# A change to a kernel

A Trainium2 kernel in raw Bass. Each change is traced through the code before it is run; then its result is given, and at the end why.

## The inputs

From the reference program:

~~~python
D_MODEL = 1024
BATCH = 1
SEQ = 512
DEPTH = 2
N_MIXERS = 2
N_GDN_LAYERS = (DEPTH + 1) // 2
N_DIFF_LAYERS = DEPTH // 2
GDN_HEADS = 8
GDN_DK = 128
GDN_DV = 128
GDN_QK = GDN_HEADS * GDN_DK
GDN_V = GDN_HEADS * GDN_DV
GDN_CONV = 4
GDN_CHUNK = 64
GDN_IN = 2 * GDN_QK + 2 * GDN_V + 2 * GDN_HEADS
DIFF_HEADS = 8
DIFF_HD = D_MODEL // (2 * DIFF_HEADS)
DIFF_IN = 3 * D_MODEL
DIFF_Q_BLOCK = 128
ROPE_THETA = 10000.0
FFN_HIDDEN = 2816
FFN_CONV = 3
DEEPNORM_ALPHA = (2.0 * DEPTH) ** 0.25
DEEPNORM_BETA = (8.0 * DEPTH) ** -0.25
LN_EPS = 1e-5
RMS_EPS = 1e-6
kernel_name = "hybrid_gdn_diffattn_convffn_deepnorm"
_drawn_inputs = setup_inputs
def setup_inputs(seed: int = 0) -> dict:
    key = jax.random.key(seed)
    ks = jax.random.split(key, 24)
    f32 = jnp.float32
    nrm = lambda k, shape, s: jax.random.normal(k, shape, f32) * s
    x = jax.random.normal(ks[0], (BATCH, SEQ, D_MODEL), f32)
    offset = jax.random.randint(ks[1], (BATCH, 1), 0, 4096, dtype=jnp.int32)
    positions = offset + jnp.arange(SEQ, dtype=jnp.int32)[None, :]
    ng, nd = N_GDN_LAYERS, N_DIFF_LAYERS
    conv_ch = 2 * GDN_QK + GDN_V
    dt = jnp.exp(jax.random.uniform(ks[2], (ng, GDN_HEADS), f32, math.log(1e-3), math.log(1e-1)))
    return {
        "x": x,
        "positions": positions,
        "gdn_w_in": nrm(ks[3], (ng, D_MODEL, GDN_IN), D_MODEL ** -0.5),
        "gdn_conv_w": nrm(ks[4], (ng, GDN_CONV, conv_ch), GDN_CONV ** -0.5),
        "gdn_a_log": jnp.log(jax.random.uniform(ks[5], (ng, GDN_HEADS), f32, 1.0, 16.0)),
        "gdn_dt_bias": dt + jnp.log(-jnp.expm1(-dt)),
        "gdn_norm_w": 1.0 + nrm(ks[6], (ng, GDN_DV), 0.02),
        "gdn_w_out": nrm(ks[7], (ng, GDN_V, D_MODEL), GDN_V ** -0.5 * DEEPNORM_BETA),
        "diff_w_in": nrm(ks[8], (nd, D_MODEL, DIFF_IN), D_MODEL ** -0.5),
        "diff_lam_q1": nrm(ks[9], (nd, DIFF_HD), 0.1),
        "diff_lam_k1": nrm(ks[10], (nd, DIFF_HD), 0.1),
        "diff_lam_q2": nrm(ks[11], (nd, DIFF_HD), 0.1),
        "diff_lam_k2": nrm(ks[12], (nd, DIFF_HD), 0.1),
        "diff_subln_w": 1.0 + nrm(ks[13], (nd, 2 * DIFF_HD), 0.02),
        "diff_w_out": nrm(ks[14], (nd, D_MODEL, D_MODEL), D_MODEL ** -0.5 * DEEPNORM_BETA),
        "ffn_w_up": nrm(ks[15], (DEPTH, D_MODEL, 2 * FFN_HIDDEN), D_MODEL ** -0.5),
        "ffn_conv_w": nrm(ks[16], (DEPTH, FFN_CONV, 2 * FFN_HIDDEN), FFN_CONV ** -0.5),
        "ffn_conv_b": nrm(ks[17], (DEPTH, 2 * FFN_HIDDEN), 0.01),
        "ffn_w_down": nrm(ks[18], (DEPTH, FFN_HIDDEN, D_MODEL), FFN_HIDDEN ** -0.5 * DEEPNORM_BETA),
        "ln_mix_g": 1.0 + nrm(ks[19], (DEPTH, D_MODEL), 0.02),
        "ln_mix_b": nrm(ks[20], (DEPTH, D_MODEL), 0.01),
        "ln_ffn_g": 1.0 + nrm(ks[21], (DEPTH, D_MODEL), 0.02),
        "ln_ffn_b": nrm(ks[22], (DEPTH, D_MODEL), 0.01),
    }
def setup_inputs(seed=0):
    import zlib
    import numpy as np
    out = dict(_drawn_inputs(seed))
    spreads = {}
    factors = {'gdn_norm_w': 24.165,
     'diff_lam_q1': 34.724,
     'diff_lam_k1': 50.096,
     'diff_lam_k2': 33.04,
     'diff_subln_w': 24.876,
     'ffn_conv_b': 8.0,
     'ln_mix_b': 3.1,
     'ln_ffn_b': 3.054,
     'diff_lam_q2': 8.0}
    for name, (base, spread) in spreads.items():
        noise = np.random.default_rng([zlib.crc32(name.encode()), seed]).standard_normal(out[name].shape)
        drawn = base * np.exp(spread * noise) if base else spread * noise
        out[name] = __import__('jax').numpy.asarray(drawn.astype(out[name].dtype))
    for name, factor in factors.items():
        out[name] = (out[name] * factor).astype(out[name].dtype)
    return out
~~~

## The kernel

This version passes the check below. Parts that the changes do not touch are left out, as marked.

~~~python
from contextlib import ExitStack
import itertools
import math
import numpy as np
import concourse.bass as bass
from concourse import mybir
F32 = mybir.dt.float32
F32R = mybir.dt.float32r
BF16 = mybir.dt.bfloat16
I32 = mybir.dt.int32
ALU = mybir.AluOpType
ACT = mybir.ActivationFunctionType
AX = mybir.AxisListType
ds = bass.ds
P = 128
T = 512
NT = T // P
D = 1024
KT = D // P
# ... lines 20 to 23 left out
JT = FFN // P
# ... lines 25 to 33 left out
RAW = 2
# ... lines 35 to 54 left out
C_GDN_OUT = C_GDN_IN + 4 * HEADS
C_UP = [C_GDN_OUT + HEADS, 0]
C_DOWN = [C_UP[0] + 2 * JT, 0]
C_V = C_DOWN[0] + JT
C_QK = C_V + KT
C_ATT_OUT = C_QK + 2 * HEADS
# ... lines 61 to 64 left out
T_UP = [T_GDN_IN + 4 * HEADS, 0]
T_QK = T_UP[0] + 2 * JT
T_UP[1] = T_QK + 2 * HEADS
BOTH = (0, 1)
def numbered(keys):
    return {k: i + 1 for i, k in enumerate(keys)}, len(keys)
# ... lines 71 to 78 left out
PE_AT, PE_N = numbered(["kk", "qk", "kt", "lt", "bc"] + levels(["tt", "vt"], inside=("tt",))
                       + ["v0", "w", "S0", "v1", "S1", "v2", "S2", "v3", "o", "ms"])
DVE_AT, DVE_N = numbered(["L", "Lb", "Lc", "R", *SOLVE, "T0", "A", "Rw", "P8", "kd", "T8", "P16", "T16", "P32", "Rv", "T32",
                          "P64", "TT64", "S0", "S1", "S2"])
O_AT, O_N = numbered(["o1", "og", "hi", "lo"])
ACT_AT, ACT_N = numbered(["LT", *[f"TT{s}" for s in LEVELS], "v0", "w", "v1", "v2", "v3", "sq", "ln", "rms"])
DEC_AT, DEC_N = numbered(["DD", "DT", "er"])
POOL_AT, POOL_N = numbered(["qd", "mA"])
ORDER = (3, 0, 1, 2)
IA, IA_N = numbered(["q tap", "q silu", "q sq", "q hi", "k tap", "k silu", "k sq", "k hi", "q ln", "q exp", "k ln",
                     "k exp"])
ID, ID_N = numbered(["q1", "q2", "q lo", "k1", "k2", "k lo", "q norm", "k norm"])
VA, VA_N = numbered(["tap", "silu"])
VD, VD_N = numbered(["1", "2"])
# ... lines 93 to 102 left out
def build(nc, a):
    ctx = ExitStack()
    with ctx:
        def sb(name, shape, dt=F32):
            return ctx.enter_context(nc.sbuf_tensor(name, shape, dt))
        def sem(name):
            return ctx.enter_context(nc.semaphore(name))
# ... lines 110 to 123 left out
        sin = sb("sin", [P, T])
        ident = sb("ident", [P, P])
        upto = sb("upto", [P, P])
        after = sb("after", [P, P])
        level = sb("level", [P, len(LEVELS) + 1, P])
        same = sb("same", [P, P])
# ... lines 130 to 136 left out
        swap = sb("swap", [P, P])
# ... lines 138 to 148 left out
        small = sb("small", [P, 16])
# ... lines 150 to 182 left out
        PB, ROW, KD, ER, DT, DD, LT, TM, TT, RW, RV, QD = (pair(n, i) for i, n in enumerate(
# ... lines 184 to 187 left out
        qk_raw = [place("uh", i, f"qk_raw{i}", [P, T]) for i in range(2)]
        rope1 = [place("uh", 2 + i, f"rope1{i}", [P, T]) for i in range(2)]
        rope2 = [place("uh", 4 + i, f"rope2{i}", [P, T]) for i in range(2)]
        qr = place("uh", 6, "qr", [P, T])
        kr = place("uh", 8, "kr", [P, T])
# ... lines 193 to 216 left out
        bank = [ctx.enter_context(nc.psum_tensor(f"bank{i}", [P, T], F32)) for i in range(8)]
        def X(e, i):
            return bank[2 + 3 * e + i]
        raw_loaded = [sem(f"raw_loaded{i}") for i in range(RAW)]
        hi_ready, lo_ready, chunk_done = sem("hi_ready"), sem("lo_ready"), sem("chunk_done")
        bank_read = [sem("bank_read0"), sem("bank_read1")]
        x_loaded = [sem(f"x_loaded{i}") for i in range(NT)]
        params_loaded, rope_loaded, stored = sem("params_loaded"), sem("rope_loaded"), sem("stored")
        wab_loaded, wab_zero, gb_loaded = sem("wab_loaded"), sem("wab_zero"), sem("gb_loaded")
        pick_ready = sem("pick_ready")
        heads_loaded, taps_loaded, lam_loaded = sem("heads_loaded"), sem("taps_loaded"), sem("lam_loaded")
        taps_turned, taps_ready = sem("taps_turned"), sem("taps_ready")
        rows_stored, row_loaded = sem("rows_stored"), [sem("row_loaded0"), sem("row_loaded1")]
        masks_ready, eps_ready = sem("masks_ready"), sem("eps_ready")
        place_ready = sem("place_ready")
        o_dve, diff_act = sem("o_dve"), sem("diff_act")
        turned = sem("turned")
        x_split = sem("x_split")
        x_hi_ready = sem("x_hi_ready")
        vec_turned, vec_ready = sem("vec_turned"), sem("vec_ready")
        ab_psum, ab_dve, ab_act = sem("ab_psum"), sem("ab_dve"), sem("ab_act")
        rope_dve, rope_act = sem("rope_dve"), sem("rope_act")
        lam_dve, lam_act = sem("lam_dve"), sem("lam_act")
        in_act, in_dve, in_sums = sem("in_act"), sem("in_dve"), sem("in_sums")
        in_v_act, in_v_dve, decayed = sem("in_v_act"), sem("in_v_dve"), sem("decayed")
        d_pe, d_dve, d_act, d_pool = sem("d_pe"), sem("d_dve"), sem("d_act"), sem("d_pool")
        tb_done, ln_act, ln_dve, ln_pool = sem("tb_done"), sem("ln_act"), sem("ln_dve"), sem("ln_pool")
        f_act, f_dve = sem("f_act"), sem("f_dve")
# ... lines 245 to 250 stand in the diff
            return x.rearrange("p (b h j) -> p b h j", h=2, j=s)[:, :, h, :]
        def wait_read(eng, r, half_t):
            eng.wait_ge(bank_read[r % 2], half_t + 2)
        def wait_done(eng, stage, tb, half):
            kind, count = DONE[stage, tb, half]
            eng.wait_ge(tb_done if kind == "half" else chunk_done, count)
        def fcw(l, j, t):
            return vec[:, l, ds(j * 2 * JT + t, 1)] if j < 2 else vec[:, 2, ds(l * 2 * JT + t, 1)]
        def fcb(l, t):
            return vec[:, 3, ds(l * 2 * JT + t, 1)]
        def gcw(j, t):
            return vec[:, 4, ds(j * 24 + t, 1)]
        gdn_nw = vec[:, 0, 88:89]
        att_nw = vec[:, 0, 89:90]
        neg_lam = small[:, 4:5]
        att_w = small[:, 5:6]
        bias_rms = eps[:, 0:1]
        bias_ln = eps[:, 1:2]
        bias_rms_small = eps[:, 2:3]
        rows_dram = nc.dram_tensor("decay_rows", (HEADS, T), F32, kind="Internal").ap()
# ... lines 271 to 302 left out
        def _(sp):
            def load(base, it, r, src, first=False):
                if not first:
                    sp.wait_ge(lo_ready, base + WS * it + r - RAW + 1)
                nk, nn = src.shape[1], src.shape[2]
                dst = raw[:, (base + r) % RAW, 0:nk * nn].rearrange("p (k n) -> p k n", k=nk)
                sp.dma_start(dst, src).then_inc(raw_loaded[(base + r) % RAW], 16)
# ... lines 310 to 328 left out
            def param(dst, src, loaded=params_loaded):
                sp.dma_start(dst, src).then_inc(loaded, 16)
# ... lines 331 to 393 left out
            for tb in range(NT):
# ... lines 395 to 401 left out
                else:
                    for half in range(2):
                        c = slice(half * T, (half + 1) * T)
# ... lines 405 to 408 left out
        def _(pool):
# ... lines 410 to 448 left out
            made(nc.gpsimd.memset(swap[:, :], 0.0))
            v = swap[:, :].rearrange("p (b h j) -> p b h j", b=2, h=2)
# ... lines 451 to 464 left out
                                            ER[e][:, :, :], ALU.mult).then_inc(d_pool, 1)
                    pool.wait_ge(d_dve, D_DVE0 + h * DVE_N + DVE_AT["A"])
                    nc.gpsimd.tensor_tensor(AT[e][:, :, :], AT[e][:, :, :], rep(upto[:, :]),
                                            ALU.mult).then_inc(d_pool, 1)
            def affine(i):
                for tb in range(POOL_TB[i]):
                    y = x_tok[:, tb, :]
                    if tb == 0:
                        pool.wait_ge(gb_loaded, 32 * (i + 1))
                    pool.wait_ge(ln_dve, LN[i, "n", tb])
                    nc.gpsimd.tensor_tensor(y, y, gb[:, 0, :], ALU.mult).then_inc(ln_pool, 1)
                    pool.wait_ge(ln_pool, LP[i, "g", tb])
                    nc.gpsimd.tensor_tensor(y, y, gb[:, 1, :], ALU.add).then_inc(ln_pool, 1)
            affine(1)
            pool.wait_ge(rope_act, 2)
            pool.wait_ge(v_out, 2 * NT)
            def rope_cos(g, kind):
                wait_read(pool, kind, T_QK // 2 + g)
# ... lines 483 to 496 stand in the diff
        @block.scalar
        def _(act):
            def hi(j, tb):
                for half in range(2):
                    act.wait_ge(turned, stage_x(j, tb, half))
                    nc.scalar.activation(tokens(x_hi, tb, half), turned_bank(j, tb, half), ACT.Copy).then_inc(x_hi_ready, 1)
            act.wait_ge(eps_ready, 1)
            nc.scalar.activation(small[:, 9:10], eps[:, 1:2], ACT.Copy)
            hi(0, 0)
            hi(0, 1)
            split_hi(act, 0, 0, 0)
            hi(0, 2)
            hi(0, 3)
            act.wait_ge(wab_loaded, 16)
            act.wait_ge(wab_zero, 1)
            nc.scalar.activation(wab[:, :, 0:2 * HEADS], w_ab[:, :, :], ACT.Copy).then_inc(wab_act, 1)
            split_hi(act, 0, 0, 1)
            nc.scalar.preload_act_table_set("natural_log_exp_and_others")
# ... lines 515 to 564 left out
            def norm_ln(h, e, i):
                act.wait_ge(in_sums, 2 * h + i + 1)
                nc.scalar.activation(sq_qk[i][:, :], X(e, i)[:, :], ACT.Ln, bias=bias_rms).then_inc(in_act, 1)
# ... lines 568 to 570 left out
            def differences(h, e):
                act.wait_ge(d_dve, 1 + h * DVE_N)
                act.wait_ge(row_loaded[e], 8 * (h - e) + 16)
                for dst, col, sign in ((DD, neg_col, 1.0), (DT, gcol, -1.0)):
                    for n in range(NT):
                        ins = nc.scalar.activation(dst[e][:, n, :], ROW[e][:, n, :], ACT.Relu,
                                                   bias=col[:, n, ds(h, 1)], scale=sign)
                    ins.then_inc(diff_act, 1)
            def decay(h, e, i):
                act.wait_ge(diff_act, 2 * h + i + 1)
                dst = (DD, DT)[i][e]
                nc.scalar.activation(dst[:, :, :], dst[:, :, :], ACT.Exp, scale=-1.0).then_inc(decayed, 1)
# ... lines 583 to 588 left out
            def step(h, e, more):
# ... lines 590 to 593 left out
                def copied(s):
                    pe("tt" if s == LEVELS[0] else f"tt{s}")
                    nc.scalar.activation(TT[e][:, :, :], v3(X(e, 1 if s == LEVELS[0] else 2)), ACT.Copy).then_inc(d_act, 1)
                def values(n):
                    pe(f"v{n}")
                    nc.scalar.activation(S_V[e][:, 1, :], X(e, 1)[:, n * P:(n + 1) * P], ACT.Copy).then_inc(d_act, 1)
# ... lines 600 to 603 left out
                nc.scalar.activation(LT[e][:, :, :], v3(X(e, 0)), ACT.Copy).then_inc(d_act, 1)
# ... lines 605 to 633 left out
                nc.scalar.activation(WN[e][:, :, :], v3(X(e, 0)), ACT.Copy, scale=-1.0).then_inc(d_act, 1)
# ... lines 635 to 651 left out
                nc.scalar.activation(PB[e][:, :, :].rearrange("p n t -> p (n t)"), X(e, 2)[:, :],
# ... lines 653 to 659 left out
                nc.scalar.activation(rms, X(e, 0)[:, :], ACT.Ln, bias=bias_rms).then_inc(d_act, 1)
# ... lines 661 to 696 left out
            def load_sqrt():
                nc.scalar.activation(small[:, 8:9], eps[:, 1:2], ACT.Sqrt)
# ... lines 699 to 720 left out
            def down(l):
                i, j, b = 2 * l + 1, 2 * l + 2, C_DOWN[l]
                for k in range(2, JT):
                    split(b + k)
                    if l == 0 and k in (6, 9):
                        t, count = (sin, 10) if k == 6 else (cos, 18)
                        act.wait_ge(rope_dve, count)
                        nc.scalar.activation(t[:, :], t[:, :], ACT.Sin).then_inc(rope_act, 1)
                    if l == 0 and k == 10:
                        act.wait_ge(lam_dve, 2)
                        nc.scalar.activation(small[:, 2:4], small[:, 0:2], ACT.Exp).then_inc(lam_act, 1)
# ... lines 732 to 764 left out
                        else:
                            act.wait_ge(f_dve, 1 + 4 * p + 3)
                            nc.scalar.activation(u_hi[:, ds(2 * it + s, 1), :].rearrange("p a t -> p (a t)"), acc,
                                                 ACT.Copy).then_inc(f_act, 1)
                tiles(0)
                with act.Fori(1, JT // 2) as it:
                    tiles(it)
            mixer_out(0)
            ffn(0)
            down(0)
            for k in range(4, KT + 2):
                split_hi(act, C_V, 0, k)
            for tb in range(NT):
                for half in range(2):
                    wait_done(act, ST_V, tb, half)
                    nc.scalar.activation(v_tok[:, tb, half * T:(half + 1) * T], bank[2 * tb + half][:, :],
                                         ACT.Copy).then_inc(v_out, 1)
            act.wait_ge(lam_dve, LAM_DVE)
# ... lines 783 to 789 stand in the diff
                h = 2 * it + r
                more = not (isinstance(h, int) and h == HEADS - 1)
                def exps(qb):
                    W = (qb + 1) * P
                    for c in range(2):
                        act.wait_ge(t_dve, 1 + h * TD_N + TD["max", qb, c])
                        nc.scalar.activation(Eb[qb % 2][c][:, 0:W], bank[4 + 2 * (qb % 2) + c][:, 0:W], ACT.Exp,
                                             bias=att_col[:, qb % 2, 0, c:c + 1],
                                             accum_out=att_col[:, qb % 2, 1, c:c + 1]).then_inc(t_act, 1)
                def turned_p(qb):
                    W = (qb + 1) * P
                    act.wait_ge(t_pe, 1 + h * TP_N + TP["turn", qb])
                    nc.scalar.activation(PTs[qb % 2][:, 0:W], bank[2][:, 0:W], ACT.Copy).then_inc(t_act, 1)
                exps(0)
                if not more:
                    split_hi(act, C_QK, it, 2 * r + 4)
                if not (isinstance(h, int) and h == 0):
                    out_hi(h - 1)
# ... lines 808 to 823 left out
                if not more:
                    hold_hi(act, C_ATT_OUT + 6, (rope_head, R_DVE0 + RD_N * h + RD["kr"]))
                    hold_hi(act, C_ATT_OUT + 7, (rope_head, R_DVE0 + RD_N * h + RD["kr"]))
# ... lines 827 to 851 left out
        def _(dve):
            nc.vector.memset(eps[:, 0:1], RMS_EPS)
            nc.vector.memset(eps[:, 2:3], RMS_EPS * SMALL * SMALL)
            nc.vector.memset(small[:, :], 0.0)
            for i, s in enumerate([*bank_read, in_act, in_dve, d_pe, d_dve, d_act, d_pool, f_act, f_dve,
                                   t_pe, t_dve, t_act, rope_head]):
                start = D_DVE0 if s is d_dve else R_DVE0 if s is rope_head else 1
# ... lines 859 to 874 left out
            nc.vector.tensor_tensor(pick[0:4 * HEADS, :], ident[0:4 * HEADS, 0:2 * HEADS],
                                    ident[0:4 * HEADS, 2 * HEADS:4 * HEADS], ALU.add).then_inc(pick_ready, 1)
            split_lo(dve, 0, 0, 1)
            split_lo(dve, 0, 0, 2)
            nc.vector.tensor_reduce(place_in[:, :], ident[:, :].rearrange("p (b j) -> p j b", j=BASE), AX.X,
                                    ALU.add).then_inc(place_ready, 1)
# ... lines 881 to 888 left out
            nc.vector.tensor_tensor(a_in, a_in, row, ALU.add).then_inc(ab_dve, 1)
# ... lines 890 to 893 left out
            nc.vector.tensor_scalar(ab[:, 1, :, HEADS:], ab[:, 1, :, HEADS:], 1.0, F32_MAX, ALU.add,
# ... lines 895 to 898 left out
            nc.vector.tensor_tensor(a_in, a_in, z, ALU.add).then_inc(ab_dve, 1)
# ... lines 900 to 910 left out
            def tap(h, r, j):
# ... lines 912 to 919 left out
                ins = nc.vector.scalar_tensor_tensor(acc[:, sh:T], bank[r % 2][:, 0:T - sh], gcw(3 - sh, i * 8 + h),
                                                     acc[:, sh:T], ALU.mult, ALU.add)
# ... lines 922 to 931 left out
            def gated(h, e):
                dve.wait_ge(d_act, 1 + h * ACT_N + ACT_AT["sq"])
                nc.vector.scalar_tensor_tensor(TM[e][:, :, :].rearrange("p n t -> p (n t)"), X(e, 2)[:, :], gdn_nw,
# ... lines 935 to 952 left out
            def solve(h, e):
                def own(name):
                    dve.wait_ge(d_dve, D_DVE0 + h * DVE_N + DVE_AT[name])
                rows_of = X(1 - e, 2)[:, 0:NT * BASE * BASE].rearrange("p (n m j) -> p n m j", m=BASE, j=BASE)
                dve.wait_ge(d_pe, 1 + h * PE_N + PE_AT["bc"])
                nc.vector.scalar_tensor_tensor(Tc[:, :, :], rows_of[:, :, BASE - 1, :], place_in[:, BASE - 1:BASE],
                                               place_in[:, :].unsqueeze(1).to_broadcast([P, NT, BASE]), ALU.mult,
                                               ALU.add).then_inc(d_dve, 1)
                before = "c0"
                for m in range(BASE - 2, 0, -1):
# ... lines 963 to 966 left out
                    nc.vector.tensor_tensor(Tc[:, :, 0:m], Tc[:, :, 0:m], step_c[:, :, 0:m], ALU.add).then_inc(d_dve, 1)
                    before = f"a{m}"
            def step(h, e, more, first=False):
# ... lines 970 to 983 left out
                def masked(i):
                    pe(f"P{LEVELS[i]}")
                    if i == len(LEVELS) - 1:
                        nc.vector.tensor_scalar(quarter(PB[e], 1, 0), quarter(v3(X(e, 0)), 1, 0), -1.0, None,
                                                ALU.mult).then_inc(d_dve, 1)
                        return
                    nc.vector.tensor_tensor(PB[e][:, :, :], v3(X(e, 0)), rep(level[:, i + 1, :]),
                                            ALU.mult).then_inc(d_dve, 1)
                def added(i):
                    s = LEVELS[i]
                    if i < len(LEVELS) - 1:
                        pe(f"T{s}")
                        old = halves(TM[e][:, :, :].rearrange("p n t -> p (n t)"), s, 0)
                        nc.vector.tensor_tensor(old, halves(X(e, 1)[:, :], s, 0), old, ALU.add).then_inc(d_dve, 1)
                    else:
                        pe(f"TT{s}")
                        act(f"TT{s}")
                        nc.vector.tensor_copy(quarter(TT[e], 0, 1), quarter(v3(X(e, 2)), 0, 1)).then_inc(d_dve, 1)
# ... lines 1002 to 1005 left out
                nc.vector.tensor_tensor(LM[e][:, :, :], v3(X(e, 0)), DD[e][:, :, :], ALU.mult).then_inc(d_dve, 1)
# ... lines 1007 to 1009 left out
                nc.vector.tensor_reduce(Lc[:, :, :], TM[e][:, :, :].rearrange("p n (b j) -> p n j b", j=BASE), AX.X,
                                        ALU.add).then_inc(d_dve, 1)
# ... lines 1012 to 1029 left out
                nc.vector.tensor_tensor(AT[e][:, :, :], v3(X(e, 1)), DT[e][:, :, :], ALU.mult).then_inc(d_dve, 1)
# ... lines 1031 to 1033 left out
                nc.vector.tensor_tensor(RW[e][:, :, :], v3(X(e, 2)), bc(bege), ALU.mult).then_inc(d_dve, 1)
                masked(0)
                nc.vector.tensor_tensor(KD[e][:, :, :], v3(X(e, 2)), bc(kdecs), ALU.mult).then_inc(d_dve, 1)
# ... lines 1037 to 1058 left out
                nc.vector.tensor_tensor(RV[e][:, :, :], v3(X(1 - e, 2)), bc(beta), ALU.mult).then_inc(d_dve, 1)
# ... lines 1060 to 1075 left out
                for n in range(NT - 1):
                    pe(f"S{n}")
                    S, new = S_V[e][:, 0, :], X(e, 0)[:, n * P:(n + 1) * P]
# ... lines 1079 to 1083 left out
                    else:
                        own(f"S{n - 1}")
                        nc.vector.scalar_tensor_tensor(S, S, ER[e][:, n, P - 1:P], new, ALU.mult,
                                                       ALU.add).then_inc(d_dve, 1)
# ... lines 1088 to 1126 left out
            def stats(i, tb):
                def own(*key):
                    dve.wait_ge(ln_dve, LN[i, *key])
                for half in range(2):
# ... lines 1131 to 1133 left out
                    nc.vector.scalar_tensor_tensor(z, z, ALPHA, psum, ALU.mult,
                                                   ALU.add).then_inc(ln_dve, 1)
# ... lines 1136 to 1141 left out
            def scaled(i, tb):
# ... lines 1143 to 1153 left out
                for half in range(2):
                    c = slice(half * T, (half + 1) * T)
                    nc.vector.scalar_tensor_tensor(y[:, c], y[:, c], rstd, gb[:, 1, c], ALU.mult,
                                                   ALU.add).then_inc(ln_dve, 1)
# ... lines 1158 to 1177 left out
            def table(t, shift, k):
                dve.wait_ge(rope_dve, k)
                nc.vector.tensor_scalar(turns[:, :], ang[:, :], 1.0 / TWO_PI, shift, ALU.mult, ALU.add).then_inc(rope_dve, 1)
                dve.wait_ge(rope_dve, k + 1)
                nc.vector.tensor_scalar(turns[:, :], turns[:, :], ROUND, ROUND, ALU.add, ALU.subtract).then_inc(rope_dve, 1)
                src = ang
                for i, part in enumerate(two_pi_parts()):
                    dve.wait_ge(rope_dve, k + 2 + i)
                    nc.vector.scalar_tensor_tensor(t[:, :], turns[:, :], -part, src[:, :], ALU.mult,
                                                   ALU.add).then_inc(rope_dve, 1)
                    src = t
                dve.wait_ge(rope_dve, k + 6)
                nc.vector.tensor_scalar(t[:, :], t[:, :], shift * TWO_PI, 3.1415925, ALU.add, ALU.min).then_inc(rope_dve, 1)
                dve.wait_ge(rope_dve, k + 7)
                nc.vector.tensor_scalar(t[:, :], t[:, :], -3.1415925, None, ALU.max).then_inc(rope_dve, 1)
            def angles():
                dve.wait_ge(rope_loaded, 2 * 16)
                nc.vector.tensor_copy(ang[:, :], pos_i[:, :]).then_inc(rope_dve, 1)
                dve.wait_ge(rope_dve, 1)
                nc.vector.tensor_scalar(ang[:, :], ang[:, :], inv_f[:, 0:1], None, ALU.mult).then_inc(rope_dve, 1)
            def lambda_sums():
                dve.wait_ge(lam_loaded, 4 * 16)
                for i in range(2):
                    ins = nc.vector.tensor_tensor(lamp[:, i, :], lamv[:, 2 * i, :], lamv[:, 2 * i + 1, :], ALU.mult)
# ... lines 1202 to 1207 stand in the diff
                dve.wait_ge(lam_dve, 3)
                nc.vector.tensor_scalar(neg_lam, small[:, 6:7], -LAM_INIT, None, ALU.add).then_inc(lam_dve, 1)
                dve.wait_ge(vec_ready, 4)
                nc.vector.tensor_scalar(att_w, att_nw, (1.0 - LAM_INIT) * SMALL, None, ALU.mult).then_inc(lam_dve, 1)
            def down(l):
                i, j, b = 2 * l + 1, 2 * l + 2, C_DOWN[l]
                for k in range(2, JT):
                    split(b + k)
                    if l == 0 and k == 4:
                        angles()
                        table(sin, 0.0, 2)
                    if l == 0 and k == 7:
                        table(cos, 0.25, 10)
                    if l == 0 and k == 8:
# ... lines 1222 to 1227 stand in the diff
                stats(i, 0)
                scaled(i, 0)
                stats(i, 1)
                scaled(i, 1)
                if l == 0:
                    lo(j, 0)
                stats(i, 2)
                scaled(i, 2)
                if l == 0:
                    lo(j, 1)
                    split(C_V + 2)
                    split(C_V + 3)
                stats(i, 3)
                scaled(i, NT - 1)
                if l == 0:
                    lo(j, 2)
                    lo(j, 3)
            def ffn(l):
                def tiles(it):
                    for r in range(4):
# ... lines 1248 to 1256 left out
                        nc.vector.scalar_tensor_tensor(acc[:, 1:T], b[:, 0:T - 1], fcw(l, 1, t),
                                                       acc[:, 1:T], ALU.mult, ALU.add).then_inc(f_dve, 1)
                        dve.wait_ge(f_dve, 1 + n0 + 1)
                        nc.vector.scalar_tensor_tensor(acc[:, 2:T], b[:, 0:T - 2], fcw(l, 0, t),
                                                       acc[:, 2:T], ALU.mult,
                                                       ALU.add).then_inc(bank_read[r % 2], 1)
                        if not gate:
                            wait_read(dve, 1, T_UP[l] // 2 + 2 * it + s)
                            nc.vector.tensor_tensor(acc, acc_a[:, s, :], acc, ALU.mult).then_inc(f_dve, 1)
                            dve.wait_ge(f_act, 1 + 4 * p + 4)
                            slot = ds(2 * it + s, 1)
                            nc.vector.tensor_tensor(u_lo[:, slot, :].rearrange("p a t -> p (a t)"), acc,
                                                    u_hi[:, slot, :].rearrange("p a t -> p (a t)").bitcast(F32),
                                                    ALU.subtract).then_inc(f_dve, 1)
                tiles(0)
                with dve.Fori(1, JT // 2) as it:
                    tiles(it)
            mixer_out(0)
            ffn(0)
            down(0)
            for k in range(4, KT + 2):
                split_lo(dve, C_V, 0, k)
# ... lines 1279 to 1293 stand in the diff
                ms, rstd = att_rms[:, 0, :], att_rms[:, 1, :]
                dve.wait_ge(n_act, NA_N * h + NA["std"])
                nc.vector.reciprocal(rstd, rstd).then_inc(n_dve, 1)
                n_own(h, "inv")
                nc.vector.scalar_tensor_tensor(rstd, ms, F32_MAX / P, rstd, ALU.is_le, ALU.mult).then_inc(n_dve, 1)
            def scaled_out(h):
                n_own(h, "flag")
                for qb in range(NT):
                    block_o = att_o[:, qb * P:(qb + 1) * P]
                    ins = nc.vector.tensor_scalar(block_o, block_o, att_rms[:, 1, qb:qb + 1], None, ALU.mult)
                ins.then_inc(n_dve, 1)
            def out_lo(h):
                slot = ds(h, 1)
                dve.wait_ge(n_act, NA_N * h + NA["hi"])
                nc.vector.scalar_tensor_tensor(u_lo[:, slot, :].rearrange("p a t -> p (a t)"), bank[3][:, :], att_w,
                                               u_hi[:, slot, :].rearrange("p a t -> p (a t)").bitcast(F32),
                                               ALU.mult, ALU.subtract).then_inc(n_dve, 1)
            def step(it, r):
# ... lines 1312 to 1316 left out
                def maxima(qb):
                    for c in range(2):
                        dve.wait_ge(t_pe, 1 + h * TP_N + TP["sc", qb, c])
                        nc.vector.tensor_reduce(att_col[:, qb % 2, 0, c:c + 1],
                                                bank[4 + 2 * (qb % 2) + c][:, 0:(qb + 1) * P], AX.X,
                                                ALU.max, negate=True).then_inc(t_dve, 1)
                def mix(qb):
# ... lines 1324 to 1330 left out
                    nc.vector.scalar_tensor_tensor(Pm[qb % 2][:, 0:W], e0, col[:, 2, 0:1], e1, ALU.mult,
                                                   ALU.add).then_inc(t_dve, 1)
                rope(h, 1)
                if not first:
                    row_factor(h - 1)
                maxima(0)
                if not first:
                    scaled_out(h - 1)
                mix(0)
                maxima(1)
                if not first:
                    out_lo(h - 1)
                if not more:
                    split_lo(dve, C_QK, it, 2 * r + 4)
                mix(1)
                maxima(2)
                split_lo(dve, C_QK, it, 2 * r + (4 if more else 5))
                maxima(3)
                mix(2)
                if not more:
                    hold_lo(dve, C_ATT_OUT + 4)
# ... lines 1352 to 1363 stand in the diff
                nc.vector.tensor_reduce(att_rms[:, 0, :], att_sq[:, :].rearrange("p (n d) -> p n d", n=NT), AX.X,
                                        ALU.add).then_inc(n_dve, 1)
            rope(0, 0)
            split_lo(dve, C_QK, 0, 3)
            step(0, 0)
            with dve.Fori(0, PAIRS - 1) as it:
                for r in (1, 2):
                    step(it, r)
            step(0, HEADS - 1)
            row_factor(HEADS - 1)
            scaled_out(HEADS - 1)
            out_lo(HEADS - 1)
            hold_lo(dve, C_ATT_OUT + 7)
            mixer_out(1)
            ffn(1)
            down(1)
        @block.tensor
        def _(pe):
# ... lines 1382 to 1398 left out
            def unit(i, tb, k, c, K, hi, lo, held, done, which=BOTH):
                pe.wait_ge(lo_ready, c + 1)
                tok, (high, low) = slice(tb * P, (tb + 1) * P), chunk_at(c)
                for half in which:
                    out, cols = bank[OUT_BANKS[i][tb][half]][:, :], slice(half * T, (half + 1) * T)
# ... lines 1404 to 1410 left out
            def block_products(b, s, k, last, cols=slice(0, T)):
# ... lines 1412 to 1415 left out
                ins = nc.tensor.matmul(out, lo, x_hi[:, k, cols], start=False, stop=last)
                if last and cols.stop == T:
                    ins.then_inc(chunk_done, 1)
            def project(h, q0, q1):
                for q in range(q0, q1):
# ... lines 1421 to 1425 left out
                    last = (k, i) == (KT - 1, 2)
                    ins = nc.tensor.matmul(bank[r % 2][:, :], w[:, r, k * P:(k + 1) * P], x[:, k, :],
                                           start=(k, i) == (0, 0), stop=last)
                    if last:
                        ins.then_inc(chunk_done, 1)
            def square_sum(h, e, i):
                pe.wait_ge(in_act, 1 + IA_N * h + IA["qk"[i] + " hi"])
                nc.tensor.matmul(X(e, i)[:, :], ones_r[:, :], sq_hi[:, :], start=True, stop=False)
                pe.wait_ge(in_dve, 1 + ID_N * h + ID["qk"[i] + " lo"])
                nc.tensor.matmul(X(e, i)[:, :], ones_r[:, :], sq_lo[:, :], start=False,
# ... lines 1436 to 1438 left out
            def step(h, e, more):
# ... lines 1440 to 1462 left out
                def four(i, lhsT, rhs, turn=False):
                    for n in range(NT):
                        out = X(e, i)[:, n * P:(n + 1) * P]
# ... lines 1466 to 1470 left out
                def part(i, lhsT, rhs, s, h):
                    for n in range(NT):
                        c = slice(n * P, (n + 1) * P)
                        ins = nc.tensor.matmul(halves(X(e, i)[:, c], s, h), lhsT[e][:, n, :], halves(rhs[e][:, n, :], s, h),
                                               start=True, stop=True)
                    ins.then_inc(d_pe, 1)
                def quarters(i, lhsT, rhs, m, cols):
                    half = [slice(0, P // 2), slice(P // 2, P)]
                    for n in range(NT):
                        out = X(e, i)[half[m], n * P + cols * P // 2:n * P + (cols + 1) * P // 2]
# ... lines 1481 to 1498 left out
                nc.tensor.matmul(X(1 - e, 2)[:, 0:NT * BASE * BASE], same[:, :], TT[e][:, 0:2, :].rearrange("p a b -> p (a b)"),
# ... lines 1500 to 1508 left out
                for n in range(NT):
                    ins = nc.tensor.transpose(X(1 - e, 2)[:, n * P:(n + 1) * P], vT[e][:, n * P:(n + 1) * P], ident[:, :])
# ... lines 1511 to 1545 left out
                for n in range(NT):
                    c = slice(n * P, (n + 1) * P)
                    ins = nc.tensor.matmul(X(e, 1)[:, c], TT[e][:, n, :], RV[e][:, n, :], start=True, stop=(n == 0))
                    if n > 0:
# ... lines 1550 to 1553 left out
                        ins = nc.tensor.matmul(X(e, 1)[:, c], WN[e][:, n, :], S, start=False, stop=True)
# ... lines 1555 to 1559 left out
                    else:
                        fill(3)
                        nc.tensor.matmul(X(e, 2)[:, c], S, QD[e][:, n, :], start=True, stop=False)
                    act(f"v{n}")
                    if n < NT - 1:
                        if n == 0:
                            act("w")
                        nc.tensor.matmul(X(e, 0)[:, c], KD[e][:, n, :], V, start=True, stop=True)
                    nc.tensor.matmul(X(e, 2)[:, c], V, AT[e][:, n, :], start=(n == 0), stop=True).then_inc(d_pe, 1)
# ... lines 1569 to 1573 left out
                nc.tensor.matmul(X(e, 0)[:, :], mean_h[:, :], PB[e][:, :, :].rearrange("p n t -> p (n t)"),
                                 start=True, stop=True).then_inc(d_pe, 1)
            early, late = slice(0, T // 2), slice(T // 2, T)
# ... lines 1577 to 1642 left out
            def ffn_start(l):
                early, late = slice(0, T // 2), slice(T // 2, T)
# ... lines 1645 to 1701 left out
            v_unit(0, 0)
            turn_out(1, 1)
            v_unit(0, 1)
            v_unit(1, 0)
            v_unit(1, 1)
            turn_out(1, 2)
            for tb, k in itertools.product(BOTH, (2, 3)):
                v_unit(tb, k)
            turn_out(1, 3)
            for tb, k in itertools.product((2, 3), range(HELD)):
                v_unit(tb, k)
            for k in range(HELD, KT):
                for tb in range(NT):
                    v_unit(tb, k)
            def project_qk(g, odd, p0, p1):
                for p in range(p0, p1):
                    kind, k = p // KT, p % KT
                    if k == 0:
# ... lines 1720 to 1728 stand in the diff
                for qb in range(NT):
                    c = slice(qb * P, (qb + 1) * P)
                    ins = nc.tensor.transpose(bank[3][:, c], att_o[:, c], ident[:, :])
                ins.then_inc(n_pe, 1)
            def step(it, r):
                h = 2 * it + r
                last = isinstance(h, int) and h == HEADS - 1
                def dve(*key):
                    pe.wait_ge(t_dve, 1 + h * TD_N + TD[key])
                def act(*key):
                    pe.wait_ge(t_act, 1 + h * TA_N + TA[key])
                def fill(p0, p1):
                    if last:
                        for tb, half, k in [piece for p, *piece in ATT_FILL if p0 <= p < p1]:
                            if (tb, k) == (0, 0):
                                pe.wait_ge(bank_read[half], T_UP[1] // 2 + 1)
                            if (tb, half, k) == (1, 0, 0):
                                act("exp", 2, 1)
# ... lines 1747 to 1749 left out
                def scores(qb):
# ... lines 1751 to 1753 left out
                    for c in range(2):
                        half = slice(P // 2 * c, P // 2 * (c + 1))
                        nc.tensor.matmul(bank[4 + 2 * (qb % 2) + c][:, 0:W], qr[half, qb * P:W], kr[half, 0:W],
                                         start=True, stop=False)
                    for c in range(2):
                        nc.tensor.matmul(bank[4 + 2 * (qb % 2) + c][:, qb * P:W], ident_16[:, :], causal_16[:, :],
                                         start=False, stop=True).then_inc(t_pe, 1)
                def turn(qb):
                    dve("Pm", qb)
                    if qb > 0:
                        act("PT", qb - 1)
                    for kb_ in range(qb + 1):
                        c = slice(kb_ * P, (kb_ + 1) * P)
                        ins = nc.tensor.transpose(bank[2][:, c], Pm[qb % 2][:, c], ident[:, :])
                    ins.then_inc(t_pe, 1)
                def values(qb):
                    act("PT", qb)
                    for kb_ in range(qb + 1):
                        ins = nc.tensor.matmul(bank[3][:, qb * P:(qb + 1) * P], PTs[qb % 2][:, kb_ * P:(kb_ + 1) * P],
                                               vh[:, kb_, :], start=(kb_ == 0), stop=(kb_ == qb))
                    if qb == NT - 1:
# ... lines 1775 to 1781 stand in the diff
                scores(1)
                fill(3, 4)
                if not first:
                    turned_out(h - 1)
                fill(4, 5)
                turn(0)
                scores(2)
                pe.wait_ge(v_head, h + 1)
                if not first:
                    pe.wait_ge(n_dve, ND_N * (h - 1) + ND["lo"])
                values(0)
                fill(5, 7)
                turn(1)
                scores(3)
                values(1)
                fill(7, 11)
# ... lines 1798 to 1805 stand in the diff
                fill(15, 16)
                act("PT", NT - 1)
# ... lines 1808 to 1814 stand in the diff
                    step(it, r)
            step(0, HEADS - 1)
            pe.wait_ge(t_act, 1 + (HEADS - 1) * TA_N + TA["exp", 3, 1])
            mixer_unit(1, 2, 0)
            mixer_unit(1, 2, 1)
            turned_out(HEADS - 1)
            mixer_unit(1, 2, 2)
            mixer_unit(1, 2, 3)
            for k in (HEADS - 2, HEADS - 1):
                pe.wait_ge(n_dve, ND_N * (k + 1))
                for tb in BOTH:
                    mixer_unit(1, tb, k)
            mixer_rest(1)
            ffn_start(1)
            ffn(1)
            down(1)
TA, TA_N = numbered([("exp", 0, 0), ("exp", 0, 1), ("PT", 0), ("exp", 1, 0), ("exp", 1, 1), ("PT", 1), ("exp", 2, 0), ("exp", 2, 1),
                     ("exp", 3, 0), ("exp", 3, 1), ("PT", 2), ("PT", 3)])
def mixed(qb):
    return [("rec", qb), ("e1", qb), ("Pm", qb)]
def highest(qb):
    return [("max", qb, c) for c in range(2)]
# ... lines 1837 to 1843 stand in the diff
R_DVE0 = 1 + RD_N
VEC_ROWS = [90, 88, 88, 88, 96]
N_PARAMS = DEPTH * 4 + 2
N_MASKS = 2 + 1 + 2 + 2 + 4 + 1 + 3 + 3 + 1 + 3 * len(LEVELS) + 2 + 2 + 3
AB_DVE = 12
def finished():
    last = [C_GDN_OUT + HEADS - 1, C_DOWN[0] + JT - 1, C_V + KT - 1, C_ATT_OUT + HEADS - 1, C_DOWN[1] + JT - 1]
    at, n = {}, 0
    for stage, tb, half in itertools.product(range(5), range(NT), range(2)):
        if half == 1 and tb == NT - 1:
            at[stage, tb, half] = "chunk", last[stage] + 1
        else:
            n += 1
            at[stage, tb, half] = "half", n
    return at
DONE = finished()
ST_OUT, ST_V = [0, 1, 3, 4], 2
def norm_steps(i):
# ... lines 1862 to 1869 left out
LN, _ = numbered([key for i in range(2 * DEPTH) for key in norm_steps(i)])
LN_START = list(itertools.accumulate([0] + [len(norm_steps(i)) for i in range(2 * DEPTH)]))
LP, _ = numbered([(i, key, tb) for i in range(2 * DEPTH) for tb in range(POOL_TB[i]) for key in ("g", "b")])
# ... lines 1873 to 1878 left out
def kernel(**inputs):
# ... lines 1880 to 1885 left out
    aps = {n: nc.dram_tensor(f"in_{n}", v.shape, mybir.dt.from_np(v.dtype), kind="ExternalInput").ap()
           for n, v in arrays.items()}
    aps["out"] = nc.dram_tensor("out_x", (1, T, D), F32, kind="ExternalOutput").ap()
# ... lines 1889 to 1891 left out
~~~

## The check

Each version is built for the chip and then run in the instruction-level simulator with its race detector on. The run must end, and the outputs must be finite and agree with the reference within bounds. A version can fail by a data race, a semaphore race, a deadlock, NaN or inf, wrong values, a read of memory that it has not written, or a refusal by the build. The simulator fills memory that was never written with NaN and refuses most reads of bytes that still belong to an earlier tile. The race detector takes semaphore waits and drains, with what follows from them, as order. Queue order serves between TensorE's matmuls and transposes, except in the row-tile case below; on another engine it does not order a compute instruction's write after an earlier compute instruction's read, whatever the distance. It also counts as data races, when nothing orders them, two engines on one PSUM bank and 32-partition quadrant, reads included; two matmuls from different row tiles of one tiling mode into one bank and quadrant; and two Pool instructions in which different Q7 cores both read or both write the same 16 partitions, the cores being counted from each operand's start partition. A wait on an engine's compute instruction covers its earlier compute instructions. Most reads of SBUF or PSUM bytes last written under another tensor's name are refused, padding included.

## Change 1, to the kernel above

~~~diff
--- before.py
+++ after.py
@@ -245,6 +245,7 @@
         v_psum, v_out = sem("v_psum"), sem("v_out")
         wab_act, wab_dve, abT_act = sem("wab_act"), sem("wab_dve"), sem("abT_act")
         t_pe, t_dve, t_act, v_head = sem("t_pe"), sem("t_dve"), sem("t_act"), sem("v_head")
+        q_sin, sign_ready = sem("q_sin"), sem("sign_ready")
         rot_pe, rope_pool, rope_head = sem("rot_pe"), sem("rope_pool"), sem("rope_head")
         n_pe, n_act, n_dve = sem("n_pe"), sem("n_act"), sem("n_dve")
         def halves(x, s, h):
@@ -483,14 +484,23 @@
                 pool.wait_ge(rope_head, R_DVE0 - RD_N + RD_N * g + (RD["qr"] if kind == 0 else RD["kr"]))
                 nc.gpsimd.tensor_tensor(rope1[kind][:, :], qk_raw[kind][:, :], cos[:, :],
                                         ALU.mult).then_inc(rope_pool, 1)
+            def rope_sin(g):
+                pool.wait_ge(rope_pool, 2 * g + 1)
+                for b in range(4):
+                    src, dst = slice(32 * (b ^ 1), 32 * (b ^ 1) + 32), slice(32 * b, 32 * b + 32)
+                    nc.gpsimd.tensor_tensor(rope2[0][dst, :], qk_raw[0][src, :], sin[src, :],
+                                            ALU.mult).then_inc(q_sin, 1)
+                    pool.wait_ge(q_sin, 4 * g + b + 1)
             def take_v(g):
                 nc.gpsimd.tensor_copy(vh[:, :, :], v_tok[:, :, ds(g * P, P)]).then_inc(v_head, 1)
             rope_cos(0, 0)
+            rope_sin(0)
             rope_cos(0, 1)
             take_v(0)
             with pool.Fori(0, HEADS - 1) as h:
-                for kind in range(2):
-                    rope_cos(h + 1, kind)
+                rope_cos(h + 1, 0)
+                rope_sin(h + 1)
+                rope_cos(h + 1, 1)
                 pool.wait_ge(t_pe, 1 + TP_N * h + TP["pv"])
                 take_v(h + 1)
             affine(3)
@@ -783,7 +793,7 @@
             def take(g, kind):
                 act.wait_ge(chunk_done, C_QK + 2 * g + kind + 1)
                 if not (isinstance(g, int) and g == 0):
-                    act.wait_ge(rope_pool, 2 * g + kind - 1)
+                    act.wait_ge(*((q_sin, 4 * g) if kind == 0 else (rope_pool, 2 * g)))
                 nc.scalar.activation(qk_raw[kind][:, :], bank[kind][:, :], ACT.Copy,
                                      scale=(HD ** -0.5 if kind == 0 else 1.0)).then_inc(bank_read[kind], 1)
             def step(it, r):
@@ -1202,6 +1212,8 @@
                 ins.then_inc(lam_dve, 1)
                 dve.wait_ge(lam_dve, 1)
                 nc.vector.tensor_reduce(small[:, 0:2], lamp[:, :, :], AX.X, ALU.add).then_inc(lam_dve, 1)
+            def signs():
+                nc.vector.tensor_reduce(small[:, 7:8], swap[:, :], AX.X, ALU.add, negate=True).then_inc(sign_ready, 1)
             def lambda_rest():
                 dve.wait_ge(lam_act, 1)
                 nc.vector.tensor_tensor(small[:, 6:7], small[:, 3:4], small[:, 2:3], ALU.subtract).then_inc(lam_dve, 1)
@@ -1222,6 +1234,7 @@
                         lambda_sums()
                     if l == 0 and k == 12:
                         lambda_rest()
+                        signs()
                 if l == 0:
                     hold_lo(dve, C_V)
                     hold_lo(dve, C_V + 1)
@@ -1279,15 +1292,20 @@
             split_lo(dve, C_QK, 0, 2)
             dve.wait_ge(rope_act, 2)
             dve.wait_ge(lam_dve, LAM_DVE)
+            dve.wait_ge(sign_ready, 1)
             def rope(g, kind):
                 name = "qk"[kind]
                 last = R_DVE0 + RD_N * g
-                dve.wait_ge(rot_pe, 2 * g + kind + 1)
-                nc.vector.tensor_tensor(rope2[kind][:, :], bank[4 + kind][:, :], sin[:, :], ALU.mult).then_inc(rope_head, 1)
-                dve.wait_ge(rope_head, last + RD["rope2 " + name])
-                dve.wait_ge(rope_pool, 2 * g + kind + 1)
-                dst = (qr, kr)[kind]
-                nc.vector.tensor_tensor(dst[:, :], rope1[kind][:, :], rope2[kind][:, :], ALU.add).then_inc(rope_head, 1)
+                if kind == 0:
+                    dve.wait_ge(q_sin, 4 * g + 4)
+                    nc.vector.scalar_tensor_tensor(qr[:, :], rope2[0][:, :], small[:, 7:8], rope1[0][:, :], ALU.mult,
+                                                   ALU.add).then_inc(rope_head, 1)
+                else:
+                    dve.wait_ge(rot_pe, g + 1)
+                    nc.vector.tensor_tensor(rope2[1][:, :], bank[5][:, :], sin[:, :], ALU.mult).then_inc(rope_head, 1)
+                    dve.wait_ge(rope_head, last + RD["rope2 k"])
+                    dve.wait_ge(rope_pool, 2 * g + 2)
+                    nc.vector.tensor_tensor(kr[:, :], rope1[1][:, :], rope2[1][:, :], ALU.add).then_inc(rope_head, 1)
             def n_own(h, name):
                 dve.wait_ge(n_dve, ND_N * h + ND[name])
             def row_factor(h):
@@ -1352,12 +1370,13 @@
                 mix(3)
                 if more:
                     split_lo(dve, C_QK, it, 2 * r + 5)
-                    rope(h + 1, 0)
                 else:
                     hold_lo(dve, C_ATT_OUT + 5)
                 dve.wait_ge(t_pe, 1 + h * TP_N + TP["pv"])
                 nc.vector.tensor_scalar(att_o[:, :], bank[3][:, :], ROOT_MAX, -ROOT_MAX, ALU.min,
                                         ALU.max).then_inc(n_dve, 1)
+                if more:
+                    rope(h + 1, 0)
                 if not more:
                     hold_lo(dve, C_ATT_OUT + 6)
                 dve.wait_ge(n_act, NA_N * h + NA["sq"])
@@ -1720,9 +1739,9 @@
                         pe.wait_ge(lo_ready, C_QK + 2 * g + kind + 1)
                         pe.wait_ge(bank_read[kind], T_QK // 2 + g + 1)
                     block_products(kind, (C_QK + 2 * odd + kind) % WS, k, k == KT - 1)
-            def rotate(g, kind):
-                wait_read(pe, kind, T_QK // 2 + g)
-                nc.tensor.matmul(bank[4 + kind][:, :], swap[:, :], qk_raw[kind][:, :], start=True,
+            def rotate_k(g):
+                wait_read(pe, 1, T_QK // 2 + g)
+                nc.tensor.matmul(bank[5][:, :], swap[:, :], qk_raw[1][:, :], start=True,
                                  stop=True).then_inc(rot_pe, 1)
             def turned_out(h):
                 pe.wait_ge(n_dve, ND_N * h + ND["o"])
@@ -1775,7 +1794,7 @@
                         ins.then_inc(t_pe, 1)
                 first = isinstance(h, int) and h == 0
                 fill(0, 1)
-                rotate(h, 1)
+                rotate_k(h)
                 fill(1, 3)
                 pe.wait_ge(rope_head, R_DVE0 + RD_N * h + RD["kr"])
                 scores(0)
@@ -1798,8 +1817,6 @@
                 turn(2)
                 fill(11, 13)
                 values(2)
-                if not last:
-                    rotate(h + 1, 0)
                 turn(3)
                 fill(13, 15)
                 values(3)
@@ -1808,7 +1825,6 @@
             pe.wait_ge(v_out, 2)
             project_qk(0, 0, 0, 2 * KT)
             pe.wait_ge(v_out, 2 * NT)
-            rotate(0, 0)
             step(0, 0)
             with pe.Fori(0, PAIRS - 1) as it:
                 for r in (1, 2):
@@ -1837,7 +1853,7 @@
 TD, TD_N = numbered([*highest(0), *mixed(0), *highest(1), *mixed(1), *highest(2), *highest(3), *mixed(2), *mixed(3)])
 TP, TP_N = numbered([("sc", 0, 0), ("sc", 0, 1), ("sc", 1, 0), ("sc", 1, 1), ("turn", 0), ("sc", 2, 0), ("sc", 2, 1),
                      ("turn", 1), ("sc", 3, 0), ("sc", 3, 1), ("turn", 2), ("turn", 3), "pv"])
-RD, RD_N = numbered(["rope2 q", "qr", "rope2 k", "kr"])
+RD, RD_N = numbered(["qr", "rope2 k", "kr"])
 ND, ND_N = numbered(["oc", "ms", "inv", "flag", "o", "lo"])
 NA, NA_N = numbered(["sq", "std", "hi"])
 D_DVE0 = 1 + DVE_N
~~~

### Trace

1. Hunks in order.
 - Semaphores `q_sin` and `sign_ready` are added.
 - Pool: `rope_sin(g)` does four 32-partition multiplies `qk_raw[0]` × `sin` → `rope2[0]`, with input and output blocks exchanged. It sits between `rope_cos(g, 0)` and `rope_cos(g, 1)`.
 - ACT `take`: kind 0 waits `q_sin` ≥ 4g, kind 1 `rope_pool` ≥ 2g (as before).
 - DVE: `signs()` writes `small[:, 7:8]` from `swap`, called at k == 12 of `down(0)`.
 - DVE `rope`: q becomes one `scalar_tensor_tensor`; k uses `rot_pe` ≥ g+1.
 - DVE `step`: `rope(h + 1, 0)` moves behind the read of `bank[3]`.
 - PE: `rotate` becomes `rotate_k` on `bank[5]`; two q rotations into `bank[4]` go.
 - `RD` loses "rope2 q": `RD_N` = 3, `R_DVE0` = 4.

2. Counts of `rope_head`. It starts at `R_DVE0` = 4. Head 0 raises it to 5 (qr), 6 (rope2 k), 7 (kr); head 1 to 8, 9, 10; head 7 ends at 28.
 - In `rope`, `last + RD["rope2 k"]` is 4+3g+2: 6 for g=0, 9 for g=1, 27 for g=7. Right.
 - Pool waits 4−3+3g+1 for kind 0: 2, 5, 8, and 23 for g=7. The value 5 is qr(0), 23 is qr(6). For kind 1: 4, 7, 10, where 7 is kr(0).
 - PE waits 4+3h+3 before `scores(0)`, so 7 for h=0. The counts agree.

3. Counts of `q_sin` and `rot_pe`. `rope_sin(0)` gives 1 to 4, `rope_sin(1)` 5 to 8, `rope_sin(7)` 29 to 32. `take(1, 0)` waits 4, `take(7, 0)` 28. DVE waits 4g+4: 4, 8, 32. `rot_pe` is raised once a head, and `rope(g, 1)` waits g+1. `rope_pool` is still raised only by `rope_cos`, twice a head, so 2g+1 and 2g+2 name the right instructions.

4. Do different Q7 cores touch the same partitions unordered? `rope_cos(g, 0)` reads `qk_raw[0]` partitions 32-47 with core 2; `rope_sin` b=0 reads them with core 0. The Trainium skill's GPSIMD page says consecutive Pool instructions are no barrier between cores. `pool.wait_ge(rope_pool, 2 * g + 1)` orders that pair. Between the four blocks stands `pool.wait_ge(q_sin, 4 * g + b + 1)`, and after b=3 it waits 4g+4, which also precedes the next `rope_cos`. For `sin`, every Pool read of a block uses cores 0 and 1. For `rope2[0]`, each destination block is always written by cores 0 and 1. Closed.

5. Legality on Pool: 32 partitions starting at 0, 32, 64 or 96, SBUF fp32, both inputs starting together at `src`. Only the output starts elsewhere. No PSUM is touched. The page states no rule that input and output must start together, and the check counts cores per operand start. Nothing printed refuses it.

6. Is the block exchange right? b^1 gives destination 0-31 from 32-63, 32-63 from 0-31, 64-95 from 96-127 and 96-127 from 64-95. That matches `v` with b=2, h=2, j=32, and HD = 64. `sin` is taken at the source partition, not the destination. Rotary frequency depends on j only, and both halves of a pair share it, so the values are equal provided `inv_f` repeats every 32; its load is left out.

7. Sign. The old product was swap.T @ q. Rotation needs −q[m+32] in a first half, so swap[m+32, m] = −1, and +q[m−32] in a second half, so swap[m−32, m] = +1. A first-half row therefore sums to +1 and a second-half row to −1. `negate=True` gives −1 and +1, exactly the signs of the destination partitions. Taking unnegated row sums would have inverted them, so the negation is needed. The fills of `swap` are in left-out lines; an unsigned one would have made the old rotation wrong unless the sign sat elsewhere.

8. `signs()` operands. `swap` is written by Pool in its preamble, under that name. Before `down(0)`, DVE has followed PE products in the first mixer that use Pool's QD and masked AT, later on the Pool queue. That orders the read. `small` was zeroed by DVE; printed columns used are 0-6, 8 and 9, so 7 appears free. `dve.wait_ge(sign_ready, 1)` stands before the first `rope`.

9. Does the q add see `rope1[0]`, now that its explicit `rope_pool` wait is gone? Pool waited `rope_pool` ≥ 2g+1 before the first `q_sin` increment, so `q_sin` ≥ 4g+4 implies it. The single instruction has two full SBUF inputs and a scalar, all from partition 0.

10. Overwrites. `rope2[0]` and `rope1[0]` for g+1 are written by Pool after `rope_head` reports qr(g). `qk_raw[0]` is overwritten by `take(g, 0)` after `q_sin` ≥ 4g, which covers both readers of g−1; PE no longer reads it. `qk_raw[1]`: Pool is covered by `rope_pool` ≥ 2g, and `rotate_k(g-1)` by the `chunk_done` of a later PE projection. `rope2[1]` loses the q wait on `rope_head` in between: is its rewrite still after kr(g−1) was computed? DVE waited in `maxima` for scores, which PE issued after seeing kr. That closes it. `qr` for h+1 is written after `t_pe` "pv", hence after `scores(3)`.

11. Removed PE rotation: did its waits guard something else? It held `wait_read(pe, 0, ...)`; `project_qk` has its own `bank_read[kind]` wait. `bank[4]` then passes directly from qb 2 of one head to `scores(0)` of the next. Its readers are `maxima(2)` and `exps(2)`; `values(2)` waits `act("PT", 2)`, numbered after every exp, on PE before that write. For `bank[5]` the same wait comes before the write by `rotate_k`, and PE's wait for kr covers DVE's read of it before `scores(0)`. No PSUM conflict.

12. Aliasing with the `uh` area: DVE's first write of `qr` no longer waits `rot_pe`. Instead `q_sin` ≥ 4 follows `bank_read` of `take(0, 0)`, which follows `chunk_done` C_QK+1, after the PE products of `down(0)`. At the end, holds wait kr(7), whose DVE chain includes `q_sin` ≥ 32. Both ends are ordered.

13. Can it lock? At the end of step h, DVE waits `q_sin` 4h+8. Pool needs qr(h), `take(h+1, 0)`, and before them `take_v(h)` on pv of h−1. ACT needs `rope_sin(h)` and the projection. None needs DVE's later work. Then `rope_cos(h+1, 1)` needs kr(h), done at the start of the step. DVE now clears `bank[3]` first, so "oc" is issued before `rope`. No cycle appears.

14. Weighing: no fault found. The riskiest access is the cross-quadrant Pool read in `rope_sin`, closed by the waits on `rope_pool` and `q_sin`. Residual doubt lies in the hidden fills of `swap`, column 7 of `small`, and any left-out use of "rope2 q". The forecast is a pass.

Verdict before the run: it passes the check (chance of passing: 86 in 100).

### Result

The version passed the check. It also gave the right result on a Trainium2 chip.

## Why change 1 passed

A near version failed with a data race:

~~~text
RaceCondition: Serialization hazard (Pool instruction with Q7 core 2 reading SBUF partitions 32-47 then Pool instruction with Q7 core 0 reading SBUF partitions 32-47): the earlier instruction is Pool instruction #69 and engine Pool is only synchronized with Pool instructions through #68 when the current instruction issues; two Q7 cores both reading, or both writing, the same 16 SBUF partitions at the same time can corrupt data and hang the Pool engine (seen on trn2 hardware). Make the Pool engine wait for the earlier instruction's completion before it issues the current one.
Earlier instruction:
[cut]
~~~

From that version to this one:

~~~diff
--- before.py
+++ after.py
@@ -486,8 +486,10 @@
                                         ALU.mult).then_inc(rope_pool, 1)
             def rope_sin(g):
+                pool.wait_ge(rope_pool, 2 * g + 1)
                 for b in range(4):
                     src, dst = slice(32 * (b ^ 1), 32 * (b ^ 1) + 32), slice(32 * b, 32 * b + 32)
-                    ins = nc.gpsimd.tensor_tensor(rope2[0][dst, :], qk_raw[0][src, :], sin[src, :], ALU.mult)
-                ins.then_inc(q_sin, 1)
+                    nc.gpsimd.tensor_tensor(rope2[0][dst, :], qk_raw[0][src, :], sin[src, :],
+                                            ALU.mult).then_inc(q_sin, 1)
+                    pool.wait_ge(q_sin, 4 * g + b + 1)
             def take_v(g):
                 nc.gpsimd.tensor_copy(vh[:, :, :], v_tok[:, :, ds(g * P, P)]).then_inc(v_head, 1)
@@ -792,5 +794,5 @@
                 act.wait_ge(chunk_done, C_QK + 2 * g + kind + 1)
                 if not (isinstance(g, int) and g == 0):
-                    act.wait_ge(*((q_sin, g) if kind == 0 else (rope_pool, 2 * g)))
+                    act.wait_ge(*((q_sin, 4 * g) if kind == 0 else (rope_pool, 2 * g)))
                 nc.scalar.activation(qk_raw[kind][:, :], bank[kind][:, :], ACT.Copy,
                                      scale=(HD ** -0.5 if kind == 0 else 1.0)).then_inc(bank_read[kind], 1)
@@ -1296,5 +1298,5 @@
                 last = R_DVE0 + RD_N * g
                 if kind == 0:
-                    dve.wait_ge(q_sin, g + 1)
+                    dve.wait_ge(q_sin, 4 * g + 4)
                     nc.vector.scalar_tensor_tensor(qr[:, :], rope2[0][:, :], small[:, 7:8], rope1[0][:, :], ALU.mult,
                                                    ALU.add).then_inc(rope_head, 1)
~~~

The easiest place to break was `rope_sin`: each Pool multiply takes 32 partitions from a different start, and the cores are counted from the operand's start. `rope_cos` reads all of `qk_raw[0]`, so core 2 reads partitions 32-47; block b=0 reads `qk_raw[0][src, :]` from 32, so core 0 reads those same partitions. The line `pool.wait_ge(rope_pool, 2 * g + 1)` puts the completion of `rope_cos` before that read. `pool.wait_ge(q_sin, 4 * g + b + 1)` then completes each block before the next, and after b=3 (4g+4) before the Pool instructions behind it.

The near version had neither wait and one increment for four blocks. Its message names core 2 then core 0 on SBUF partitions 32-47, with Pool synchronized only through #68 when #69 is the earlier instruction. The buffer is not named, and the rule in the message goes by partitions, not by bytes. Of the printed Pool instructions, block b=0 is the one in which core 0 reads partitions 32-47, and `rope_cos(g, 0)` just before it reads them with core 2; the pair that the message describes fits these two, first met at g=0. The rule comes from the message; the GPSIMD page supports it by stating that consecutive Pool instructions are no barrier between cores.

The changed counts follow: 4 increments a head, hence `(q_sin, 4 * g)` in `take` and `4 * g + 4` in `rope`.

The trace in hindsight. The forecast was right. Step 4 decided it: it names core 2 against core 0 on partitions 32-47 and closes the pair with the `rope_pool` wait. Recounting gives `rope_head` 5, 6, 7 for head 0 and 28 after head 7, and `q_sin` 29 to 32 for head 7, as written. Step 6 rested on the left-out load of `inv_f`, step 7 on the left-out fills of `swap`; step 8 rested on unseen Pool order and on column 7 being free, step 12 on the placement of the `uh` area. The passing result, on simulator and chip, settles the values, the sign and the output starting at another partition than the inputs.

To carry over. When a Pool instruction is added whose operand starts at another partition than that of a neighbouring Pool instruction, count the Q7 cores from each start. Where different cores both read or both write the same 16 partitions, in whichever tensors, find the completion wait or the explicit drain between the two.
